# A change to a kernel

A Trainium2 kernel in Tile for eight cores. Each change is traced through the code before it is run; then its result is given, and at the end why.

## The inputs

From the reference program:

~~~python
D_MODEL = 1024
BATCH = 1
SEQ = 2048
DEPTH = 1
CTX_LEN = 256
GRID_W = 64
N_MIXERS = 4
BRANCH_W = D_MODEL // 2
MIX_W = N_MIXERS * BRANCH_W
HEAD_DIM = 64
N_HEADS_A = BRANCH_W // HEAD_DIM
A_CONV = 4
RG_C = 8.0
B_CONV = 3
C_CONV = 31
POOL_WINDOWS = (2, 4, 8, 16)
POOL_GROUP = BRANCH_W // len(POOL_WINDOWS)
N_IN_SLOTS = 11
IN_W = N_IN_SLOTS * BRANCH_W
RMS_EPS = 1e-6
LN_EPS = 1e-5
kernel_name = "hybrid_parallel_group_flow_backbone"
_drawn_inputs = setup_float32
def setup_float32(seed: int = 0) -> dict:
    key = jax.random.key(0)
    ks = jax.random.split(key, 26)
    f32 = jnp.float32
    nrm = lambda k, shape, s: jax.random.normal(k, shape, f32) * s
    u = jax.random.uniform(ks[12], (DEPTH, 2, BRANCH_W), f32, minval=0.9, maxval=0.999)
    pa = u ** (1.0 / RG_C)
    a_lam = jnp.log(pa) - jnp.log1p(-pa)
    return {
        "x": nrm(ks[0], (BATCH, SEQ, D_MODEL), 1.0),
        "c": nrm(ks[1], (BATCH, D_MODEL), 1.0),
        "ctx": nrm(ks[2], (BATCH, CTX_LEN, D_MODEL), 1.0),
        "c_ctx": nrm(ks[3], (D_MODEL,), 1.0),
        "mod_w": nrm(ks[4], (DEPTH, D_MODEL, 3 * D_MODEL), 0.5 * D_MODEL ** -0.5),
        "mod_b": nrm(ks[5], (DEPTH, 3 * D_MODEL), 0.02),
        "norm_g": 1.0 + nrm(ks[6], (DEPTH, D_MODEL), 0.05),
        "w_in": nrm(ks[7], (DEPTH, D_MODEL, IN_W), D_MODEL ** -0.5),
        "w_out": nrm(ks[8], (DEPTH, MIX_W, D_MODEL), MIX_W ** -0.5),
        "a_conv": nrm(ks[9], (DEPTH, 2, A_CONV, BRANCH_W), A_CONV ** -0.5),
        "a_wr": nrm(ks[10], (DEPTH, 2, N_HEADS_A, HEAD_DIM, HEAD_DIM), HEAD_DIM ** -0.5),
        "a_br": nrm(ks[11], (DEPTH, 2, BRANCH_W), 0.1),
        "a_wi": nrm(ks[13], (DEPTH, 2, N_HEADS_A, HEAD_DIM, HEAD_DIM), HEAD_DIM ** -0.5),
        "a_bi": nrm(ks[14], (DEPTH, 2, BRANCH_W), 0.1),
        "a_lam": a_lam,
        "b_conv": nrm(ks[15], (DEPTH, B_CONV, BRANCH_W), B_CONV ** -0.5),
        "c_conv": nrm(ks[16], (DEPTH, C_CONV, BRANCH_W), C_CONV ** -0.5),
        "c_ln_g": 1.0 + nrm(ks[17], (DEPTH, BRANCH_W), 0.05),
        "c_ln_b": nrm(ks[18], (DEPTH, BRANCH_W), 0.02),
        "c_pw": nrm(ks[19], (DEPTH, BRANCH_W, BRANCH_W), BRANCH_W ** -0.5),
        "c_pw_b": nrm(ks[20], (DEPTH, BRANCH_W), 0.02),
        "d_w": nrm(ks[21], (DEPTH, len(POOL_WINDOWS), POOL_GROUP, POOL_GROUP), POOL_GROUP ** -0.5),
        "d_b": nrm(ks[22], (DEPTH, len(POOL_WINDOWS), POOL_GROUP), 0.02),
        "d_scale": 1.0 + nrm(ks[23], (DEPTH, BRANCH_W), 0.1),
        "final_g": 1.0 + nrm(ks[24], (D_MODEL,), 0.05),
    }
def setup_float32(seed=0):
    import zlib
    import numpy as np
    out = dict(_drawn_inputs(seed))
    spreads = {}
    factors = {'ctx': 200.0,
     'a_br': 8.0,
     'a_bi': 5.6,
     'c_ln_g': 22.802,
     'c_ln_b': 55.519,
     'c_pw_b': 41.663,
     'd_b': 8.0,
     'd_scale': 6.321,
     'c_ctx': 2.73}
    for name, (base, spread) in spreads.items():
        noise = np.random.default_rng([zlib.crc32(name.encode()), seed]).standard_normal(out[name].shape)
        drawn = base * np.exp(spread * noise) if base else spread * noise
        out[name] = __import__('jax').numpy.asarray(drawn.astype(out[name].dtype))
    for name, factor in factors.items():
        out[name] = (out[name] * factor).astype(out[name].dtype)
    return out
def setup_inputs():
    return {k: jnp.asarray(v).astype(jnp.bfloat16) for k, v in setup_float32(0).items()}
~~~

## The kernel

This version passes the check below. Parts that the changes do not touch are left out, as marked.

~~~python
import numpy as np
from concourse import mybir
import concourse.bass as bass
from concourse.libnrt import PhysicalAddress, get_dma_mask_from_physical, logical_to_physical_core_id
F32 = mybir.dt.float32
BF = mybir.dt.bfloat16
AF = mybir.ActivationFunctionType
ALU = mybir.AluOpType
ET = mybir.EngineType
GRP = [list(range(8))]
ALL8 = ("core_a", "core_b", "hbm")
W = 512
VA, ZA, BB, BC, BV, ZB, CA, CG, ZC, DV, ZD = range(11)
NP = 4
def input_shard_spec():
    return {
        "x": (None, ALL8, None),
        "ctx": (None, ALL8, None),
        "mod_w": (None, None, ALL8),
        "mod_b": (None, ALL8),
        "a_conv": (None, None, None, ALL8),
        "a_wr": (None, None, ALL8, None, None),
        "a_wi": (None, None, ALL8, None, None),
        "a_br": (None, None, ALL8),
        "a_bi": (None, None, ALL8),
        "a_lam": (None, None, ALL8),
        "b_conv": (None, None, ALL8),
        "c_conv": (None, None, ALL8),
    }
def _pool_inv_counts():
    m = np.zeros((4, 32, 64), np.float32)
    for g, w in enumerate((2, 4, 8, 16)):
        def cnt(n):
            i = np.arange(n)
            return np.clip(i + w // 2, 0, n) - np.clip(i - w // 2, 0, n)
        m[g] = 1.0 / (np.outer(cnt(32), cnt(64)) * 4.0 ** (3 - g))
    return m.reshape(4, 2048)
def kernel(tc, ins, outs):
    nc = tc.nc
    inv_dram = nc.inline_tensor(_pool_inv_counts(), name="pool_inv")
    pid = nc.partition_id()
    with (
        tc.sbuf_pool(name="main", bufs=1) as P,
        tc.sbuf_pool(name="rot", bufs=2) as R2,
        tc.psum_pool(name="ps", bufs=1) as PS,
    ):
        with tc.manual_schedule(engines={ET.PE, ET.Activation, ET.DVE, ET.Pool, ET.SP}):
            _body(tc, nc, ins, outs[0][0], inv_dram, pid, P, R2, PS)
def _body(tc, nc, ins, out, inv_dram, pid, P, R2, PS):
    V, S, G_, T_, SP = nc.vector, nc.scalar, nc.gpsimd, nc.tensor, nc.sync
    def ip(name, shape=(128, 512)):
        return PS.tile(list(shape), F32, name=name, tag="ip", bufs=4)
    def cvp(name, shape=(128, 512)):
        return PS.tile(list(shape), F32, name=name, tag="cv", bufs=4)
    mod_all = P.tile([128, 8, 3, 2], F32, name="mod_all")
    hAB = P.tile([128, 8 * 8 * 288], BF, name="hAB")
    hX = [hAB[:, 4096 * p:4096 * p + 4096].rearrange("p (a r k c) -> p a r k c", a=2, r=8, k=8) for p in range(NP)]
    hXc = hAB[:, 16384:18432].rearrange("p (r k c) -> p r k c", r=8, k=8)
    fin = hAB[:, 0:16384].rearrange("p (r t d) -> p r t d", r=8, t=2)
    x1r = P.tile([128, 8, 256], BF, name="x1r")
    x2r = P.tile([128, 8, 256], BF, name="x2r")
    x3r = P.tile([128, 8, 128], BF, name="x3r")
    xo = P.tile([128, 2, 1024], BF, name="xo")
    xin = ins["x"][0].rearrange("(t p) d -> p t d", p=128)
    SP.dma_start(out=xo[:], in_=xin)
    cv = P.tile([128, 2, 8], BF, name="cv")
    S.preload_act_table_set("silu_and_others")
    S.dma_start(out=cv[:, 0], in_=ins["c"][0].rearrange("(p k) -> p k", k=8))
    rowsA = P.tile([16, 128], BF, name="rowsA")
    V.memset(rowsA[:], 0.0)
    S.dma_start(out=cv[:, 1], in_=ins["c_ctx"][:].rearrange("(p k) -> p k", k=8))
    cx = P.tile([32, 1024], BF, name="cx", tag="cx")
    SP.dma_start(out=cx[:], in_=ins["ctx"][0])
    mw = P.tile([128, 8, 384], BF, name="mw", tag="t8")
    SP.dma_start(out=mw[:], in_=ins["mod_w"][0].rearrange("(p k) n -> p k n", k=8))
    SP.dma_start(out=rowsA[8:11, :], in_=ins["mod_b"][0].rearrange("(r c) -> r c", c=128))
    SP.dma_start(out=rowsA[0:8, :], in_=ins["norm_g"][0].rearrange("(r c) -> r c", c=128))
    SP.dma_start(out=rowsA[11:12, :].rearrange("o (d c) -> o d c", d=2), in_=ins["a_lam"][:])
    idf = P.tile([128, 128], F32, name="idf")
    G_.memset(idf[:], 0.0)
    G_.affine_select(out=idf[:], in_=idf[:], compare_op=ALU.not_equal, fill=1.0,
                     base=0, pattern=[[-1, 128]], channel_multiplier=1)
    rows = P.tile([64, 128], BF, name="rows")
    V.memset(rows[:], 0.0)
    rows2 = P.tile([32, 128], BF, name="rows2")
    V.memset(rows2[:], 0.0)
    ident = P.tile([128, 128], BF, name="ident")
    cst = P.tile([128, 2], F32, name="cst")
    V.memset(cst[:, 0:1], -0.5)
    ss = P.tile([128, 4], F32, name="ss")
    V.memset(ss[:], 1024.0)
    NX, CO, XO = 2320, 4, 268
    V2 = P.tile([128, NX], BF, name="V2", tag="V2")
    V.memset(V2[:, 0:XO], 0.0)
    V.memset(V2[:, XO + 2047:NX], 0.0)
    V.tensor_copy(ident[:], idf[:])
    wr = P.tile([128, 2, 128], BF, name="wr")
    V.memset(wr[:], 0.0)
    Gd = P.tile([128, 48, 32], BF, name="Gd")
    U = P.tile([64, 2080], BF, name="U", tag="U")
    G_.memset(Gd[:], 0.0)
    G_.memset(U[:, 0:16], 0.0)
    G_.memset(U[:, 2062:2080], 0.0)
    win = ins["w_in"][0].rearrange("(k p) (s c) -> p k s c", p=128, s=11)
    def load_w(name, slots, q):
        t = P.tile([128, 8, len(slots), 64], BF, name=name, tag=name)
        for i, sl in enumerate(slots):
            q.dma_start(out=t[:, :, i], in_=win[:, :, sl, bass.ds(pid * 64, 64)])
        return t
    wDA = load_w("wDA", (DV, ZD, ZA, VA), SP)
    coll = tc.collective(replica_groups=GRP, shared_outs=[t[:] for t in (mod_all, hAB, x1r, x2r, x3r)], sems=14)
    with coll as cc:
        s_mod, s_h0, s_h0b, s_h1, s_h2, s_h3, s_hc, s_x1, s_x2, s_x3, *s_fs = cc.sems
        s_f = [s_fs[0:2], s_fs[2:4]]
        s_ha, s_h = [s_h0, s_h0b], [None, s_h1, s_h2, s_h3]
        junkt = P.tile([128, 2, 1024], BF, name="junkt", tag="x1s")
        S.activation(junkt[:, 0], xo[:, 0], AF.Square, accum_out=ss[:, 0:1])
        V.scalar_tensor_tensor(out=junkt[:, 1], in0=xo[:, 1], scalar=1.0, in1=xo[:, 1],
                               op0=ALU.mult, op1=ALU.mult, accum_out=ss[:, 1:2])
        sc = P.tile([128, 8, 2], BF, name="sc")
        S.activation(sc[:].rearrange("p k v -> p v k"), cv[:], AF.Silu)
        S.activation(junkt[0:32, 0], cx[:], AF.Square, accum_out=ss[0:32, 2:3])
        rstd = P.tile([128, 4], F32, name="rstd")
        V.tensor_scalar(out=rstd[:, 0:2], in0=ss[:, 0:2], scalar1=1.0 / 1024, scalar2=1e-6, op0=ALU.mult, op1=ALU.add)
        G_.tensor_tensor(out=rstd[:, 0:2], in0=rstd[:, 0:2], in1=cst[:, 0:1].to_broadcast([128, 2]), op=ALU.pow)
        V.tensor_scalar(out=rstd[:, 2:3], in0=ss[:, 2:3], scalar1=1.0 / 1024, scalar2=1e-6, op0=ALU.mult, op1=ALU.add)
        G_.tensor_tensor(out=rstd[:, 2:3], in0=rstd[:, 2:3], in1=cst[:, 0:1], op=ALU.pow)
        dg = P.tile([128, 3, 128], BF, name="dg")
        for t in range(2):
            V.tensor_scalar_mul(dg[:, t], ident[:], rstd[:, t:t + 1])
        hT = P.tile([128, NP * 2, 8, 32], BF, name="hT", tag="hT")
        hC = P.tile([128, 8, 32], BF, name="hC", tag="hC")
        for q in range(4):
            tp = ip("tp", (128, 2, 256))
            for kk in range(2):
                k = 2 * q + kk
                for t in range(2):
                    T_.matmul(tp[:, kk, t * 128:(t + 1) * 128], lhsT=xo[:, t, k * 128:(k + 1) * 128],
                              rhs=dg[:, t], start=True, stop=True)
            (S.copy if q % 2 else V.tensor_copy)(hT[:, :, 2 * q:2 * q + 2].rearrange("p q k j -> p k q j"),
                                                 tp[:].rearrange("p k (q j) -> p k q j", j=32))
        pcp = cvp("pcp")
        T_.matmul(pcp[:, 0:16], lhsT=rowsA[:], rhs=ident[0:16, 0:16], start=True, stop=True)
        mps = cvp("mps")
        for m in range(3):
            for k in range(8):
                T_.matmul(mps[:, 2 * m:2 * m + 2], lhsT=mw[:, k, m * 128:(m + 1) * 128],
                          rhs=sc[:, k], start=k == 0, stop=k == 7)
        pcA = P.tile([128, 16], F32, name="pcA")
        V.tensor_copy(pcA[:], pcp[:, 0:16])
        mod = P.tile([128, 3, 2], F32, name="mod")
        V.tensor_tensor(out=mod[:], in0=mps[:, 0:6].rearrange("p (m v) -> p m v", v=2),
                        in1=pcA[:, 8:11].unsqueeze(2).to_broadcast([128, 3, 2]), op=ALU.add)
        cc.remote_dma_broadcast_einops(mod_all[:].rearrange("p r m v -> p r (m v)"),
                                       mod[:].rearrange("p m v -> p (m v)"),
# ... lines 156 to 165 left out
        cc.remote_dma_broadcast_einops(hXc, hC[:], remote_sem=s_hc, repeat="R p k c -> S p R k c")
        cc.wait_inc(s_mod, 16, acquire=[mod_all[:]])
        mq = mod_all[:].rearrange("p r m v -> p (r m) v")
        shift = mq[:, 0:8]
        gate = mq[:, 16:24, 0]
        gs = P.tile([128, 8, 2], F32, name="gs")
        V.scalar_tensor_tensor(out=gs[:], in0=mq[:, 8:16], scalar=1.0,
                               in1=pcA[:, 0:8].unsqueeze(2).to_broadcast([128, 8, 2]), op0=ALU.add, op1=ALU.mult)
        shb = P.tile([128, 8, 2], BF, name="shb")
        V.tensor_copy(shb[:], shift)
        bias = P.tile([128, 5, 2], F32, name="bias")
        wva = P.tile([128, 8, 64], BF, name="wva", tag="wva")
        def fold_bias(w, i0, n):
            bp = cvp("bp")
            for i in range(n):
                for k in range(8):
                    T_.matmul(bp[:, 2 * i:2 * i + 2], lhsT=w[:, k, 2 * i:2 * i + 2].rearrange("p s c -> p (s c)"),
                              rhs=shb[:, k], start=k == 0, stop=k == 7)
            V.tensor_copy(bias[:, i0:i0 + n].rearrange("p i v -> p (i v)"), bp[:, 0:2 * n])
        def fold_scale(w):
            for k in range(8):
                V.tensor_scalar_mul(w[:, k], w[:, k], gs[:, k, 0:1])
        fold_bias(wDA, 0, 2)
        V.tensor_tensor(out=wva[:], in0=wDA[:, :, 3], in1=gs[:, :, 1:2].to_broadcast([128, 8, 64]), op=ALU.mult)
        fold_scale(wDA)
        bD, bA, bC, bB1, bB2 = [bias[:, i, 0:1] for i in range(5)]
        LAMC = pcA[:, 11:12]
        spt = P.tile([128, 4], F32, name="spt")
# ... lines 194 to 199 left out
        V.tensor_scalar(out=spt[:, 1:2], in0=LAMC, scalar1=-1.0, scalar2=0.0, op0=ALU.mult, op1=ALU.max)
        V.tensor_scalar(out=sp4, in0=spt[:, 0:1], scalar1=spt[:, 1:2], scalar2=4.0, op0=ALU.add, op1=ALU.mult)
        V.tensor_scalar_mul(nsp4, sp4, -1.0)
        def rows_in(dst, src):
            SP.dma_start(out=dst, in_=src)
        rows_in(rows[20:21, :].rearrange("o (d c) -> o d c", d=2), ins["a_br"][:])
# ... lines 206 to 220 left out
        hold = P.tile([1, 2], BF, name="hold")
        SP.dma_start(out=hold[:], in_=hT[0:1, 7, 7, 30:32])
        wzc = P.tile([128, 8, 512], BF, name="wzc", tag="wo2")
        SP.dma_start(out=wzc[:], in_=ins["w_in"][0, :, ZC * W:(ZC + 1) * W].rearrange("(k p) c -> p k c", p=128))
# ... lines 225 to 231 left out
        inv = P.tile([128, 1024], F32, name="inv")
# ... lines 233 to 235 left out
        cpw = P.tile([128, 4, 512], BF, name="cpw")
        SP.dma_start(out=cpw[:], in_=ins["c_pw"][0].rearrange("(k p) e -> p k e", p=128))
        dw = P.tile([128, 4, 128], BF, name="dw")
        SP.dma_start(out=dw[:], in_=ins["d_w"][0].rearrange("g p e -> p g e"))
        fg = P.tile([128, 1024], BF, name="fg")
        SP.dma_start(out=fg[:], in_=ins["final_g"][:].unsqueeze(0).to_broadcast([128, 1024]))
        def seq(ap, p):
            return ap.rearrange("p (r q j) -> p r q j", q=4, j=64)[:, :, p]
        def proj(wt, i, p, a=None):
            ps = ip("ipj", (128, 8, 64))
            x = hX[p].rearrange("p a r k c -> p r k a c")
            for k in range(8):
                lw = wt[:, k, 2 * i:2 * i + 2].rearrange("p s c -> p (s c)")
                if a is None:
                    T_.matmul(ps[:].rearrange("p r (a c) -> p r a c", a=2), lhsT=lw, rhs=x[:, :, k],
                              start=k == 0, stop=k == 7)
                else:
                    T_.matmul(ps[:, :, 32 * a:32 * a + 32], lhsT=lw, rhs=x[:, :, k, a], start=k == 0, stop=k == 7)
            return ps
        V12 = P.tile([128, 2, 48, 32], F32, name="V12", tag="V12")
        dvb = P.tile([128, 16, 64], BF, name="dvb")
        x2s = P.tile([128, 8, 256], BF, name="x2s")
        x2f = x2s[:].rearrange("p s j -> p (s j)")
        sza = P.tile([64, 2048], BF, name="sza", tag="sza")
        def D_piece(p, a=None):
            ps = proj(wDA, 0, p, a)
            c = slice(0, 64) if a is None else slice(32 * a, 32 * a + 32)
            for e in range(2) if a is None else (a,):
                o = Gd[64 * e:64 * e + 64, 8:40].rearrange("p (r q) c -> p r q c", q=4)[:, :, p]
                S.copy(o, ps[0:64, :, 32 * e:32 * e + 32])
            S.activation(seq(x2f[64:128], p)[:, :, c], ps[64:128, :, c], AF.Silu, bias=bD[64:128])
        def A_piece(p, a=None):
            ps = proj(wDA, 1, p, a)
            c = slice(0, 64) if a is None else slice(32 * a, 32 * a + 32)
            S.activation(seq(sza[:], p)[:, :, c], ps[0:64, :, c], AF.Silu, bias=bA[0:64])
            V.tensor_scalar_add(seq(V2[64:128, XO:XO + 2048], p)[:, :, c], ps[64:128, :, c], bA[64:128])
            V.tensor_scalar_add(seq(V2[0:64, XO - 1:XO + 2047], p)[:, :, c], ps[64:128, :, c], bA[64:128])
        ones = P.tile([128, 128], BF, name="ones")
        V.memset(ones[:], 1.0)
        avg = P.tile([128, 128], BF, name="avg")
        V.memset(avg[:], 1.0 / 512)
        i64 = P.tile([128, 64], BF, name="i64")
        V.tensor_add(i64[:], idf[:, 0:64], idf[:, 64:128])
        i32 = P.tile([128, 32], BF, name="i32")
        V.tensor_add(i32[:], i64[:, 0:32], i64[:, 32:64])
        LNG, LNB, PWB, DB, DS, BCV = 64, 68, 72, 76, 80, 84
        BR, BI, ACV, CCV = 20, 21, 26, 30
        pc = P.tile([128, 96], F32, name="pc")
        hbr = P.tile([128, 2], F32, name="hbr")
        cA = P.tile([128, 4, 64], BF, name="cA")
        cC = P.tile([128, 16, 32], BF, name="cC")
        dgg = P.tile([128, 8, 128], BF, name="dgg", tag="uT")
        gbc = P.tile([128, 1024], BF, name="gbc")
        def gate_row():
            for hh in range(2):
                gp = cvp("gp")
                for k in range(4):
                    T_.matmul(gp[:, k * 128:(k + 1) * 128], lhsT=ones[:], rhs=dgg[:, hh * 4 + k], start=True, stop=True)
                S.copy(gbc[:, hh * 512:hh * 512 + 512], gp[:])
        def consts():
            pcq = cvp("pcq")
            T_.matmul(pcq[:, 0:64], lhsT=rows[:], rhs=ident[0:64, 0:64], start=True, stop=True)
            V.tensor_copy(pc[:, 0:64], pcq[:, 0:64])
            V.tensor_scalar_mul(hbr[:], pc[:, BR:BR + 2], 0.5)
            for j in range(4):
                V.tensor_scalar(out=cA[:, j], in0=i64[:], scalar1=pc[:, ACV + j:ACV + 1 + j], scalar2=0.5,
                                op0=ALU.mult, op1=ALU.mult)
        def consts_c():
            hcw = P.tile([128, 16], F32, name="hcw")
            V.tensor_scalar_mul(hcw[:], pc[:, CCV:CCV + 16], 0.5)
            V.tensor_tensor(out=cC[:], in0=i32[:].unsqueeze(1).to_broadcast([128, 16, 32]),
                            in1=hcw[:].unsqueeze(2).to_broadcast([128, 16, 32]), op=ALU.mult)
        H12 = P.tile([128, 2, 16, 80], F32, name="H12", tag="H12")
# ... lines 309 to 314 left out
        for p in range(NP):
            if p == 0:
                for a in range(2):
                    cc.wait_inc(s_ha[a], 16, acquire=[hX[0][:, a]])
                    D_piece(0, a)
                    A_piece(0, a)
            else:
                cc.wait_inc(s_h[p], 16, acquire=[hX[p]])
                D_piece(p)
                A_piece(p)
# ... lines 325 to 333 left out
        hbc = P.tile([128, 1], F32, name="hbc")
        V.tensor_scalar_mul(hbc[:], bC, 0.5)
        cc.wait_inc(s_hc, 16, acquire=[hXc])
        psc = cvp("psc", (128, 8, 32))
        for k in range(8):
# ... lines 339 to 343 left out
        szc = P.tile([128, 4, 256], BF, name="szc")
        def zc_own(h):
            zp = cvp("zp", (128, 2, 256))
            for m in range(2):
                for k in range(8):
                    T_.matmul(zp[:, m], lhsT=wzc[:, k, (2 * h + m) * 128:(2 * h + m + 1) * 128], rhs=hT[:, :, k],
                              start=k == 0, stop=k == 7)
            yield
            S.activation(szc[:, 2 * h:2 * h + 2], zp[:], AF.Silu)
            yield
        d1 = G_.snap((pid + 6) // 8)
        d2 = G_.snap(((pid + 4) // 8) * 2)
        d4 = G_.snap(((pid + 2) // 8) * 4)
        def step(dst, src, ax, lo, hi, d):
            n = hi - lo
            if d is None:
                a, b = slice(lo - 1, hi - 1), slice(lo, hi)
            else:
                a, b = bass.ds(lo - d, n), bass.ds(lo + d, n)
            if ax == 0:
                G_.tensor_add(dst[:, lo:hi], src[:, a], src[:, b])
            else:
                G_.tensor_add(dst[:, :, lo:hi], src[:, :, a], src[:, :, b])
        va_, vb_ = V12[:, 0], V12[:, 1]
        def pool_v():
            step(va_, Gd, 0, 1, 47, None)
            step(vb_, va_, 0, 2, 46, d1)
            step(va_, vb_, 0, 4, 44, d2)
            step(vb_, va_, 0, 8, 40, d4)
        def relayout(dst, src, c0):
            for rh in range(2):
                for ch in range(2):
                    SP.dma_start(out=dst[64 * rh:64 * rh + 64, :, c0 + 32 * ch:c0 + 32 + 32 * ch],
                                 in_=src[64 * ch:64 * ch + 64, 8 + 16 * rh:24 + 16 * rh, :])
        av = P.tile([128, 2304], F32, name="av", tag="av")
        bv = P.tile([128, 2304], BF, name="bv", tag="bv")
        tx = P.tile([128, 2, 2304], BF, name="tx", tag="tx")
        ti, xcb = tx[:, 0], tx[:, 1]
        yb = P.tile([128, 2304], BF, name="yb", tag="yb")
        chunks = [(0, 256, CO, 256)] + [(256 + 512 * j, 512, XO, 2048) for j in range(4)]
        def A_conv(i):
            j0, n, base, T = chunks[i]
            t0 = j0 if i == 0 else j0 - 256
            xp = cvp("xp")
            for s in range(2):
                c0 = base + t0 - 3 + 2 * s
                T_.matmul(xp[0:64, 0:n], lhsT=cA[:, s], rhs=V2[:, c0:c0 + n], start=s == 0, stop=s == 1)
                c0 = base + T - 1 - t0 + 2 * s
                T_.matmul(xp[64:128, 0:n], lhsT=cA[:, 2 + s], rhs=V2[:, c0:c0 - n:-1], start=s == 0, stop=s == 1)
            yield
            V.tensor_copy(xcb[:, j0:j0 + n], xp[:, 0:n])
            yield
        def A_gate(i):
            j0, n, base, T = chunks[i]
            js = slice(j0, j0 + n)
            rp = cvp("rp")
            T_.matmul(rp[:, 0:n], lhsT=wr[:, 0], rhs=xcb[:, js], start=True, stop=True)
            igp = cvp("igp")
            T_.matmul(igp[:, 0:n], lhsT=wr[:, 1], rhs=xcb[:, js], start=True, stop=True)
            yield
            S.activation(av[:, js], rp[:, 0:n], AF.Tanh, bias=hbr[:, 0:1])
            S.activation(ti[:, js], igp[:, 0:n], AF.Tanh, bias=hbr[:, 1:2])
            S.activation(bv[:, js], av[:, js], AF.Tanh, scale=sp4, bias=sp4)
            V.scalar_tensor_tensor(out=ti[:, js], in0=ti[:, js], scalar=1.0, in1=xcb[:, js], op0=ALU.add, op1=ALU.mult)
            yield
        a2s = {}
        def A_exp(i):
            j0, n, base, T = chunks[i]
            js = slice(j0, j0 + n)
            S.activation(av[:, js], av[:, js], AF.Exp, scale=nsp4, bias=nsp4)
            a2 = P.tile([128, 512], F32, name="a2", tag="a2", bufs=5)
            a2s[i] = a2
            S.activation(a2[:, 0:n], av[:, js], AF.Square)
            V.scalar_tensor_tensor(out=a2[:, 0:n], in0=a2[:, 0:n], scalar=1.0, in1=bv[:, js], op0=ALU.add, op1=ALU.mult)
        def A_sqrt(i):
            n = chunks[i][1]
            S.activation(a2s[i][:, 0:n], a2s[i][:, 0:n], AF.Sqrt)
        def A_scan(i):
            j0, n, base, T = chunks[i]
            js = slice(j0, j0 + n)
            V.tensor_mul(a2s[i][:, 0:n], a2s[i][:, 0:n], ti[:, js])
            V.tensor_tensor_scan(out=yb[:, js], data0=av[:, js], data1=a2s[i][:, 0:n],
                                 initial=0.0 if i == 0 else yb[:, j0 - 1:j0], op0=ALU.mult, op1=ALU.add)
        ys = yb[:, 256:2304]
        x1s = P.tile([128, 8, 256], BF, name="x1s", tag="x1s")
        x1f = x1s[:].rearrange("p s j -> p (s j)")
        def A_out(j):
            yp = cvp("yp")
            T_.matmul(yp[0:64], lhsT=ident[:, 0:64], rhs=ys[:, 512 * j:512 * j + 512], start=True, stop=False)
            c0 = 2047 - 512 * j
            rv = ys[:, c0:c0 - 512:-1] if c0 >= 512 else ys[:, c0::-1]
            T_.matmul(yp[0:64], lhsT=ident[:, 64:128], rhs=rv, start=False, stop=True)
            yield
            V.tensor_mul(x1f[0:64, 512 * j:512 * j + 512], yp[0:64], sza[:, 512 * j:512 * j + 512])
            yield
        def C_piece(p):
            ps = proj(wC, 0, p)
            yield
            tg = R2.tile([64, 8, 64], BF, name="tg")
            S.activation(tg[:], ps[64:128], AF.Tanh, scale=0.5, bias=hbc[64:128])
            V.tensor_scalar_add(tg[:], tg[:], 1.0)
            V.scalar_tensor_tensor(out=seq(U[:, 15:15 + 2048], p), in0=ps[0:64], scalar=bC[0:64], in1=tg[:],
                                   op0=ALU.add, op1=ALU.mult)
            yield
        U4 = P.tile([128, 2, 2076], BF, name="U4", tag="t8")
        x3s = P.tile([128, 8, 128], BF, name="x3s")
        def C_spread():
            for s in range(4):
                for g in range(2):
                    SP.dma_start(out=U4[s * 32:(s + 1) * 32, g], in_=U[g * 32:(g + 1) * 32, s:s + 2076])
        def C_conv(q):
            up = cvp("up", (128, 4, 128))
            for m in range(8):
                for h in range(2):
                    for g in range(2):
                        l0 = h * 64 + g * 32
                        c0 = q * 1024 + h * 128 + 4 * m
                        rhs = U4[:, g, c0:c0 + 896].rearrange("p (r j) -> p r j", j=128)[:, 0::2]
                        T_.matmul(up[l0:l0 + 32], lhsT=cC[:, g * 8 + m], rhs=rhs, start=m == 0, stop=m == 7,
                                  tile_position=(0, l0))
            S.copy(x3s[:, 4 * q:4 * q + 4], up[:])
        tbz = P.tile([128, 2, 8, 64], BF, name="tbz")
        def B1_piece(p):
            ps = proj(wB, 0, p)
            yield
            tb = R2.tile([64, 8, 64], BF, name="tb")
            V.tensor_scalar_add(tb[:], ps[64:128], bB1[64:128])
            V.scalar_tensor_tensor(out=seq(Pb[:, 1:2049], p), in0=ps[0:64], scalar=bB1[0:64], in1=tb[:],
                                   op0=ALU.add, op1=ALU.mult)
            yield
        def B_conv(j):
            bp = cvp("bp")
            for s in range(3):
                T_.matmul(bp[64:128], lhsT=cB[:, s], rhs=Pb[:, 512 * j + s:512 * j + s + 512],
                          start=s == 0, stop=s == 2, tile_position=(0, 64))
            S.copy(x1f[64:128, 512 * j:512 * j + 512], bp[64:128])
        def B2_piece(p):
            ps = proj(wB, 1, p)
            yield
            o = tbz[64:128, p % 2]
            S.activation(o, ps[0:64], AF.Silu, bias=bB2[0:64])
            V.scalar_tensor_tensor(out=o, in0=ps[64:128], scalar=bB2[64:128], in1=o, op0=ALU.add, op1=ALU.mult)
            V.tensor_mul(seq(x1f[64:128], p), seq(x1f[64:128], p), o)
            yield
        wod = ins["w_out"][0]
        wo = [None] * 4
        def load_wo(i, tag):
            wo[i] = P.tile([128, 4, 1024], BF, name="wo%d" % i, tag=tag)
            if i >= 2:
                SP.dma_start(out=wo[i][:], in_=wod[512 * i:512 * i + 512].rearrange("(k p) e -> p k e", p=128))
            else:
                for s in range(2):
                    SP.dma_start(out=wo[i][64 * s:64 * s + 64],
                                 in_=wod[512 * s + 256 * i:512 * s + 256 * i + 256].rearrange("(r c) e -> c r e", c=64))
        def gate_wo(i, e=V, bs=range(4)):
            for b in bs:
                e.tensor_mul(wo[i][:, b], wo[i][:, b], gbc[:])
        S.preload_act_table_set("exp_and_others")
        relayout(dvb, Gd, 0)
        pool_v()
        relayout(hb_, vb_, 8)
        step(ha_, hb_, 1, 1, 79, None)
        step(hb_, ha_, 1, 2, 78, d1)
        step(ha_, hb_, 1, 4, 76, d2)
        step(hb_, ha_, 1, 8, 72, d4)
        G_.tensor_mul(ha_[:, :, 8:72], hb_[:, :, 8:72], inv[:].rearrange("p (r c) -> p r c", c=64))
        for rh in range(2):
            l = slice(64 * rh, 64 * rh + 64)
            G_.tensor_tensor(out=x2f[0:64, 1024 * rh:1024 * rh + 1024].rearrange("p (r c) -> p r c", c=64),
                             in0=ha_[l, :, 8:72], in1=dvb[l], op=ALU.subtract)
        cp = [C_piece(p) for p in range(4)]
        av_ = [A_conv(i) for i in range(5)]
        ag = [A_gate(i) for i in range(5)]
        b1 = [B1_piece(p) for p in range(4)]
        b2 = [B2_piece(p) for p in range(4)]
        zo = [zc_own(h) for h in range(2)]
        ao = [A_out(j) for j in range(4)]
        Pb = P.tile([64, 2050], BF, name="Pb", tag="Pb")
        V.memset(Pb[:, 0:1], 0.0)
        V.memset(Pb[:, 2049:2050], 0.0)
        def run(*gens):
            for g in gens:
                next(g)
# ... lines 527 to 551 left out
        run(ag[4], b1[1])
        pcr = cvp("pcr")
        T_.matmul(pcr[:, 0:32], lhsT=rows2[:], rhs=ident[0:32, 0:32], start=True, stop=True)
        A_exp(3)
        A_exp(4)
        run(b1[2], b1[2])
        V.tensor_copy(pc[:, 64:96], pcr[:, 0:32])
        cB = P.tile([64, 3, 64], BF, name="cB")
        for j in range(3):
            V.tensor_scalar_mul(cB[:, j], i64[0:64], pc[0:64, BCV + j:BCV + 1 + j])
        for i in range(5):
            A_sqrt(i)
# ... lines 564 to 569 left out
        C_conv(1)
        cc.remote_dma_broadcast_einops(x2r[:], x2s[:], remote_sem=s_x2, rearrange="R p (S a) c -> S p (R a) c")
        cc.wait_inc(s_x2, 16, acquire=[x2r[:]])
        cc.remote_dma_broadcast_einops(x3r[:], x3s[:], remote_sem=s_x3, rearrange="R p (S a) c -> S p (R a) c")
        cc.wait_inc(s_x3, 16, acquire=[x3r[:]])
        run(zo[0], zo[1])
        A_scan(2)
        for j in range(4):
            B_conv(j)
        A_scan(3)
        run(zo[0], zo[1])
        A_scan(4)
        load_wo(3, "V12")
        uT = P.tile([128, 4, 256], BF, name="uT", tag="uT")
        x3v = x3r[:].rearrange("p (g e) t -> p g e t", e=2)
        for e in range(2):
            for h in range(2):
                SP.dma_start(out=uT[64 * e:64 * e + 64, :, h * 128:h * 128 + 128], in_=x3v[64 * h:64 * h + 64, :, e])
        pT = P.tile([128, 4, 256], BF, name="pT", tag="wC")
        szd = P.tile([128, 4, 256], BF, name="szd", tag="hT")
        x2v = x2r[:].rearrange("p (g e) t -> p g e t", e=2)
        for e in range(2):
            SP.dma_start(out=pT[64 * e:64 * e + 64], in_=x2v[0:64, :, e])
            SP.dma_start(out=szd[64 * e:64 * e + 64], in_=x2v[64:128, :, e])
        load_wo(2, "wo2")
        load_wo(0, "av")
        load_wo(1, "tx")
        gate_wo(3, G_)
        run(b2[0], b2[0])
        mp = cvp("mp")
        for k in range(4):
            T_.matmul(mp[:, 0:256], lhsT=avg[:], rhs=uT[:, k], start=k == 0, stop=k == 3)
        uc = P.tile([128, 4, 256], F32, name="uc", tag="U")
        V.tensor_tensor(out=uc[:], in0=uT[:], in1=mp[:, 0:256].unsqueeze(1).to_broadcast([128, 4, 256]), op=ALU.subtract)
        usq = P.tile([128, 4, 256], BF, name="usq", tag="cx")
        S.activation(usq[:], uc[:], AF.Square)
        run(b2[1], b2[1])
        run(ao[0], ao[1])
        vp = cvp("vp")
        for t in range(2):
            for k in range(4):
                T_.matmul(vp[:, t:t + 1], lhsT=usq[:, k, t * 128:t * 128 + 128], rhs=avg[:, 0:1], start=k == 0, stop=k == 3)
        lr = P.tile([128, 2], F32, name="lr")
        V.tensor_scalar_add(lr[:], vp[:, 0:2], 1e-5)
        G_.tensor_tensor(out=lr[:], in0=lr[:], in1=cst[:, 0:1].to_broadcast([128, 2]), op=ALU.pow)
        gate_wo(2, G_)
        run(ao[0], ao[1])
        onesf = P.tile([128, 128], F32, name="onesf", tag="hC")
        V.memset(onesf[:], 1.0)
        dbs = P.tile([128, 4], F32, name="dbs")
        V.tensor_mul(dbs[:], pc[:, DB:DB + 4], pc[:, DS:DS + 4])
        run(ao[2], ao[3])
        dgl = P.tile([128, 2, 128], F32, name="dgl", tag="wva")
        for t in range(2):
            V.tensor_scalar_mul(dgl[:, t], idf[:], lr[:, t:t + 1])
        run(ao[2], ao[3])
        run(b2[2])
        lb = cvp("lb")
        for t in range(2):
            T_.matmul(lb[:, t * 128:t * 128 + 128], lhsT=onesf[:], rhs=dgl[:, t], start=True, stop=True)
        run(b2[2])
        V.tensor_tensor(out=uc[:], in0=uc[:], in1=lb[:, 0:256].unsqueeze(1).to_broadcast([128, 4, 256]), op=ALU.mult)
        catD = P.tile([128, 4, 256], BF, name="catD", tag="sza")
        tqs = []
        for h in range(2):
            dp = cvp("dp", (128, 2, 256))
            for gg in range(2):
                g = 2 * h + gg
                T_.matmul(dp[:, gg], lhsT=dw[:, g], rhs=pT[:, g], start=True, stop=True)
            for gg in range(2):
                g = 2 * h + gg
                tq = P.tile([128, 256], BF, name="tq", tag="tq", bufs=4)
# ... lines 642 to 644 left out
        for g in range(4):
            V.tensor_mul(catD[:, g], tqs[g][:], szd[:, g])
        su = P.tile([128, 4, 256], BF, name="su", tag="uT")
        run(b2[3])
        for k in range(4):
            S.activation(su[:, k], uc[:, k], AF.Silu, scale=pc[:, LNG + k:LNG + 1 + k], bias=pc[:, LNB + k:LNB + 1 + k])
        cc.remote_dma_broadcast_einops(x1r[:], x1s[:], remote_sem=s_x1, rearrange="R p (S a) c -> S p (R a) c")
        cc.wait_inc(s_x1, 16, acquire=[x1r[:]])
        ops = {}
        for t in range(2):
            for dh in range(2):
                ops[t, dh] = ip("op")
                T_.matmul(ops[t, dh][:], lhsT=ident[:], rhs=xo[:, t, dh * 512:dh * 512 + 512], start=True, stop=False)
        def outp(t, dh, lhs, w, last=False):
            T_.matmul(ops[t, dh][:], lhsT=lhs[:, t * 128:t * 128 + 128], rhs=w[:, dh * 512:dh * 512 + 512],
                      start=False, stop=last)
        def out_d(t):
            for dh in range(2):
                for g in range(4):
                    outp(t, dh, catD[:, g], wo[3][:, g])
        def out_c(t):
            for dh in range(2):
                for g in range(4):
                    outp(t, dh, catC[:, g], wo[2][:, g])
        gate_wo(0)
        out_d(0)
        catC = P.tile([128, 4, 256], BF, name="catC", tag="cx")
        for m in range(4):
            yq = cvp("yq")
            for k in range(4):
                T_.matmul(yq[:, 0:256], lhsT=cpw[:, k, m * 128:(m + 1) * 128], rhs=su[:, k], start=k == 0, stop=k == 3)
            V.scalar_tensor_tensor(out=catC[:, m], in0=yq[:, 0:256], scalar=pc[:, PWB + m:PWB + 1 + m],
                                   in1=szc[:, m], op0=ALU.add, op1=ALU.mult)
        gate_wo(1)
        out_c(0)
        fo = P.tile([128, 2, 1024], BF, name="fo", tag="V2")
        j3 = P.tile([128, 2, 512], BF, name="j3", tag="dvb")
        fs = P.tile([128, 2, 4], F32, name="fs")
        for t in range(2):
            for dh in range(2):
                for r in range(8):
                    outp(t, dh, x1r[:, r], wo[r // 4][:, r % 4], last=r == 7)
                if t == 0 and dh == 1:
                    out_d(1)
                    out_c(1)
                S.activation(j3[:, dh], ops[t, dh][:], AF.Square, accum_out=fs[:, t, dh:dh + 1])
            V.tensor_add(fs[:, t, 2:3], fs[:, t, 0:1], fs[:, t, 1:2])
            V.tensor_scalar(out=fs[:, t, 2:3], in0=fs[:, t, 2:3], scalar1=1.0 / 1024, scalar2=1e-6,
                            op0=ALU.mult, op1=ALU.add)
            G_.tensor_tensor(out=fs[:, t, 3:4], in0=fs[:, t, 2:3], in1=cst[:, 0:1], op=ALU.pow)
            for dh in range(2):
                ds_ = slice(dh * 512, dh * 512 + 512)
                V.scalar_tensor_tensor(out=fo[:, t, ds_], in0=ops[t, dh][:], scalar=fs[:, t, 3:4], in1=fg[:, ds_],
                                       op0=ALU.mult, op1=ALU.mult)
            ov = out.rearrange("(r t p) d -> p r t d", t=2, p=128)
            for arm in tc.SwitchCoreId([ET.Pool, ET.SP], n=256):
                rank = arm.logical % 8
                if rank:
                    dst = logical_to_physical_core_id(arm.logical - rank, arm.node_id_4, trn_type="TRN2")
                    pa = PhysicalAddress.from_phys(dst)
                    for dh in range(2):
                        ds_ = slice(dh * 512, dh * 512 + 512)
                        cc.remote_dma(fin[:, rank, t, ds_], fo[:, t, ds_], remote_sem=s_f[t][dh], pid=pa.pnc,
                                      routing_id=pa.rid, dma_engine_mask=get_dma_mask_from_physical(arm.pa.phys, dst))
                else:
                    total = 0
                    for r in range(1, 8):
                        src = logical_to_physical_core_id(arm.logical + r, arm.node_id_4, trn_type="TRN2")
                        total += bin(get_dma_mask_from_physical(src, arm.pa.phys)).count("1")
                    SP.dma_start(out=ov[:, 0, t], in_=fo[:, t])
                    for dh in range(2):
                        ds_ = slice(dh * 512, dh * 512 + 512)
                        cc.wait_inc(s_f[t][dh], total, acquire=[fin[:, 1:8, t, ds_]])
                        SP.dma_start(out=ov[:, 1:8, t, ds_], in_=fin[:, 1:8, t, ds_])
~~~

## The check

Each version is built for the chip and then run in the instruction-level simulator with its race detector on. The run must end, and the outputs must be finite and agree with the reference within bounds. A version can fail by a data race, a semaphore race, a deadlock, NaN or inf, wrong values, a read of memory that it has not written, or a refusal by the build. The simulator fills memory that was never written with NaN and refuses most reads of bytes that still belong to an earlier tile. Tile gives a tile its slot at its first write; tiles of one tag take their slots in the order in which the code first writes them, while other ready work may be reordered; a deadlock over slots is found when the kernel is built.

## Change 1, to the kernel above

~~~diff
--- before.py
+++ after.py
@@ -56,7 +56,7 @@
     hAB = P.tile([128, 8 * 8 * 288], BF, name="hAB")
     hX = [hAB[:, 4096 * p:4096 * p + 4096].rearrange("p (a r k c) -> p a r k c", a=2, r=8, k=8) for p in range(NP)]
     hXc = hAB[:, 16384:18432].rearrange("p (r k c) -> p r k c", r=8, k=8)
-    fin = hAB[:, 0:16384].rearrange("p (r t d) -> p r t d", r=8, t=2)
+    fin = hAB[:, 0:16384].rearrange("p (r u d) -> p r u d", r=8, u=4)
     x1r = P.tile([128, 8, 256], BF, name="x1r")
     x2r = P.tile([128, 8, 256], BF, name="x2r")
     x3r = P.tile([128, 8, 128], BF, name="x3r")
@@ -87,6 +87,7 @@
     ident = P.tile([128, 128], BF, name="ident")
     cst = P.tile([128, 2], F32, name="cst")
     V.memset(cst[:, 0:1], -0.5)
+    V.memset(cst[:, 1:2], 512e-6)
     ss = P.tile([128, 4], F32, name="ss")
     V.memset(ss[:], 1024.0)
     NX, CO, XO = 2320, 4, 268
@@ -108,10 +109,10 @@
             q.dma_start(out=t[:, :, i], in_=win[:, :, sl, bass.ds(pid * 64, 64)])
         return t
     wDA = load_w("wDA", (DV, ZD, ZA, VA), SP)
-    coll = tc.collective(replica_groups=GRP, shared_outs=[t[:] for t in (mod_all, hAB, x1r, x2r, x3r)], sems=14)
+    coll = tc.collective(replica_groups=GRP, shared_outs=[t[:] for t in (mod_all, hAB, x1r, x2r, x3r)], sems=18)
     with coll as cc:
         s_mod, s_h0, s_h0b, s_h1, s_h2, s_h3, s_hc, s_x1, s_x2, s_x3, *s_fs = cc.sems
-        s_f = [s_fs[0:2], s_fs[2:4]]
+        s_f = [s_fs[0:2], s_fs[2:4], s_fs[4:6], s_fs[6:8]]
         s_ha, s_h = [s_h0, s_h0b], [None, s_h1, s_h2, s_h3]
         junkt = P.tile([128, 2, 1024], BF, name="junkt", tag="x1s")
         S.activation(junkt[:, 0], xo[:, 0], AF.Square, accum_out=ss[:, 0:1])
@@ -427,14 +428,21 @@
         ys = yb[:, 256:2304]
         x1s = P.tile([128, 8, 256], BF, name="x1s", tag="x1s")
         x1f = x1s[:].rearrange("p s j -> p (s j)")
-        def A_out(j):
+        def A_out(jp):
             yp = cvp("yp")
-            T_.matmul(yp[0:64], lhsT=ident[:, 0:64], rhs=ys[:, 512 * j:512 * j + 512], start=True, stop=False)
-            c0 = 2047 - 512 * j
-            rv = ys[:, c0:c0 - 512:-1] if c0 >= 512 else ys[:, c0::-1]
-            T_.matmul(yp[0:64], lhsT=ident[:, 64:128], rhs=rv, start=False, stop=True)
-            yield
-            V.tensor_mul(x1f[0:64, 512 * j:512 * j + 512], yp[0:64], sza[:, 512 * j:512 * j + 512])
+            for e in range(2):
+                c = 1024 * jp + 512 * e
+                T_.matmul(yp[64 * e:64 * e + 64], lhsT=ident[:, 0:64], rhs=ys[:, c:c + 512], start=True, stop=False,
+                          tile_position=(0, 64 * e))
+            for e in range(2):
+                c0 = 2047 - 1024 * jp - 512 * e
+                rv = ys[:, c0:c0 - 512:-1] if c0 >= 512 else ys[:, c0::-1]
+                T_.matmul(yp[64 * e:64 * e + 64], lhsT=ident[:, 64:128], rhs=rv, start=False, stop=True,
+                          tile_position=(0, 64 * e))
+            yield
+            for e in range(2):
+                c = 1024 * jp + 512 * e
+                V.tensor_mul(x1f[0:64, c:c + 512], yp[64 * e:64 * e + 64], sza[:, c:c + 512])
             yield
         def C_piece(p):
             ps = proj(wC, 0, p)
@@ -471,12 +479,16 @@
             V.scalar_tensor_tensor(out=seq(Pb[:, 1:2049], p), in0=ps[0:64], scalar=bB1[0:64], in1=tb[:],
                                    op0=ALU.add, op1=ALU.mult)
             yield
-        def B_conv(j):
+        def B_conv(jp):
             bp = cvp("bp")
             for s in range(3):
-                T_.matmul(bp[64:128], lhsT=cB[:, s], rhs=Pb[:, 512 * j + s:512 * j + s + 512],
-                          start=s == 0, stop=s == 2, tile_position=(0, 64))
-            S.copy(x1f[64:128, 512 * j:512 * j + 512], bp[64:128])
+                for e in range(2):
+                    c = 1024 * jp + 512 * e + s
+                    T_.matmul(bp[64 - 64 * e:128 - 64 * e], lhsT=cB[:, s], rhs=Pb[:, c:c + 512],
+                              start=s == 0, stop=s == 2, tile_position=(0, 64 - 64 * e))
+            for e in range(2):
+                c = 1024 * jp + 512 * e
+                S.copy(x1f[64:128, c:c + 512], bp[64 - 64 * e:128 - 64 * e])
         def B2_piece(p):
             ps = proj(wB, 1, p)
             yield
@@ -517,7 +529,7 @@
         b1 = [B1_piece(p) for p in range(4)]
         b2 = [B2_piece(p) for p in range(4)]
         zo = [zc_own(h) for h in range(2)]
-        ao = [A_out(j) for j in range(4)]
+        ao = [A_out(j) for j in range(2)]
         Pb = P.tile([64, 2050], BF, name="Pb", tag="Pb")
         V.memset(Pb[:, 0:1], 0.0)
         V.memset(Pb[:, 2049:2050], 0.0)
@@ -574,8 +586,8 @@
         cc.wait_inc(s_x3, 16, acquire=[x3r[:]])
         run(zo[0], zo[1])
         A_scan(2)
-        for j in range(4):
-            B_conv(j)
+        B_conv(0)
+        B_conv(1)
         A_scan(3)
         run(zo[0], zo[1])
         A_scan(4)
@@ -618,11 +630,9 @@
         V.memset(onesf[:], 1.0)
         dbs = P.tile([128, 4], F32, name="dbs")
         V.tensor_mul(dbs[:], pc[:, DB:DB + 4], pc[:, DS:DS + 4])
-        run(ao[2], ao[3])
         dgl = P.tile([128, 2, 128], F32, name="dgl", tag="wva")
         for t in range(2):
             V.tensor_scalar_mul(dgl[:, t], idf[:], lr[:, t:t + 1])
-        run(ao[2], ao[3])
         run(b2[2])
         lb = cvp("lb")
         for t in range(2):
@@ -650,22 +660,30 @@
             S.activation(su[:, k], uc[:, k], AF.Silu, scale=pc[:, LNG + k:LNG + 1 + k], bias=pc[:, LNB + k:LNB + 1 + k])
         cc.remote_dma_broadcast_einops(x1r[:], x1s[:], remote_sem=s_x1, rearrange="R p (S a) c -> S p (R a) c")
         cc.wait_inc(s_x1, 16, acquire=[x1r[:]])
-        ops = {}
-        for t in range(2):
-            for dh in range(2):
-                ops[t, dh] = ip("op")
-                T_.matmul(ops[t, dh][:], lhsT=ident[:], rhs=xo[:, t, dh * 512:dh * 512 + 512], start=True, stop=False)
-        def outp(t, dh, lhs, w, last=False):
-            T_.matmul(ops[t, dh][:], lhsT=lhs[:, t * 128:t * 128 + 128], rhs=w[:, dh * 512:dh * 512 + 512],
-                      start=False, stop=last)
+        ops = []
+        for u in range(4):
+            op = ip("op")
+            ops.append(op)
+            for h in range(2):
+                T_.matmul(op[64 * h:64 * h + 64], lhsT=ident[:, 64 * (u % 2):64 * (u % 2) + 64],
+                          rhs=xo[:, u // 2, h * 512:h * 512 + 512], start=True, stop=False, tile_position=(0, 64 * h))
+        def outp(u, lhs, w, last=False):
+            for h in range(2):
+                T_.matmul(ops[u][64 * h:64 * h + 64], lhsT=lhs[:, u * 64:u * 64 + 64], rhs=w[:, h * 512:h * 512 + 512],
+                          start=False, stop=last, tile_position=(0, 64 * h))
         def out_d(t):
-            for dh in range(2):
+            for u in (2 * t, 2 * t + 1):
                 for g in range(4):
-                    outp(t, dh, catD[:, g], wo[3][:, g])
+                    outp(u, catD[:, g], wo[3][:, g])
         def out_c(t):
-            for dh in range(2):
+            for u in (2 * t, 2 * t + 1):
                 for g in range(4):
-                    outp(t, dh, catC[:, g], wo[2][:, g])
+                    outp(u, catC[:, g], wo[2][:, g])
+        fgq = P.tile([128, 512], BF, name="fgq", tag="dvb")
+        pair = P.tile([128, 128], F32, name="pair", tag="V2")
+        for h in range(2):
+            V.tensor_scalar_mul(fgq[64 * h:64 * h + 64], fg[64 * h:64 * h + 64, 512 * h:512 * h + 512], 32.0)
+            V.tensor_add(pair[:, 64 * h:64 * h + 64], idf[:, 0:64], idf[:, 64:128])
         gate_wo(0)
         out_d(0)
         catC = P.tile([128, 4, 256], BF, name="catC", tag="cx")
@@ -677,42 +695,47 @@
                                    in1=szc[:, m], op0=ALU.add, op1=ALU.mult)
         gate_wo(1)
         out_c(0)
-        fo = P.tile([128, 2, 1024], BF, name="fo", tag="V2")
-        j3 = P.tile([128, 2, 512], BF, name="j3", tag="dvb")
-        fs = P.tile([128, 2, 4], F32, name="fs")
-        for t in range(2):
-            for dh in range(2):
-                for r in range(8):
-                    outp(t, dh, x1r[:, r], wo[r // 4][:, r % 4], last=r == 7)
-                if t == 0 and dh == 1:
-                    out_d(1)
-                    out_c(1)
-                S.activation(j3[:, dh], ops[t, dh][:], AF.Square, accum_out=fs[:, t, dh:dh + 1])
-            V.tensor_add(fs[:, t, 2:3], fs[:, t, 0:1], fs[:, t, 1:2])
-            V.tensor_scalar(out=fs[:, t, 2:3], in0=fs[:, t, 2:3], scalar1=1.0 / 1024, scalar2=1e-6,
-                            op0=ALU.mult, op1=ALU.add)
-            G_.tensor_tensor(out=fs[:, t, 3:4], in0=fs[:, t, 2:3], in1=cst[:, 0:1], op=ALU.pow)
-            for dh in range(2):
-                ds_ = slice(dh * 512, dh * 512 + 512)
-                V.scalar_tensor_tensor(out=fo[:, t, ds_], in0=ops[t, dh][:], scalar=fs[:, t, 3:4], in1=fg[:, ds_],
-                                       op0=ALU.mult, op1=ALU.mult)
-            ov = out.rearrange("(r t p) d -> p r t d", t=2, p=128)
+        j3 = P.tile([128, 512], BF, name="j3", tag="bv")
+        fs = P.tile([128, 4, 2], F32, name="fs")
+        ov = out.rearrange("(r u t) (h d) -> u h t r d", u=4, t=64, h=2)
+        def finish(u):
+            sp_ = cvp("sp")
+            T_.matmul(sp_[:, 0:1], lhsT=pair[:], rhs=cst[:, 1:2], start=True, stop=False)
+            S.activation(j3[:], ops[u][:], AF.Square, accum_out=fs[:, u, 0:1])
+            yield
+            T_.matmul(sp_[:, 0:1], lhsT=pair[:], rhs=fs[:, u, 0:1], start=False, stop=True)
+            G_.tensor_tensor(out=fs[:, u, 1:2], in0=sp_[:, 0:1], in1=cst[:, 0:1], op=ALU.pow)
+            V.scalar_tensor_tensor(out=fin[:, 0, u], in0=ops[u][:], scalar=fs[:, u, 1:2], in1=fgq[:],
+                                   op0=ALU.mult, op1=ALU.mult)
             for arm in tc.SwitchCoreId([ET.Pool, ET.SP], n=256):
                 rank = arm.logical % 8
                 if rank:
                     dst = logical_to_physical_core_id(arm.logical - rank, arm.node_id_4, trn_type="TRN2")
                     pa = PhysicalAddress.from_phys(dst)
-                    for dh in range(2):
-                        ds_ = slice(dh * 512, dh * 512 + 512)
-                        cc.remote_dma(fin[:, rank, t, ds_], fo[:, t, ds_], remote_sem=s_f[t][dh], pid=pa.pnc,
-                                      routing_id=pa.rid, dma_engine_mask=get_dma_mask_from_physical(arm.pa.phys, dst))
+                    cc.remote_dma(fin[:, rank, u], fin[:, 0, u], remote_sem=s_f[u][rank // 4], pid=pa.pnc,
+                                  routing_id=pa.rid, dma_engine_mask=get_dma_mask_from_physical(arm.pa.phys, dst))
                 else:
-                    total = 0
-                    for r in range(1, 8):
-                        src = logical_to_physical_core_id(arm.logical + r, arm.node_id_4, trn_type="TRN2")
-                        total += bin(get_dma_mask_from_physical(src, arm.pa.phys)).count("1")
-                    SP.dma_start(out=ov[:, 0, t], in_=fo[:, t])
-                    for dh in range(2):
-                        ds_ = slice(dh * 512, dh * 512 + 512)
-                        cc.wait_inc(s_f[t][dh], total, acquire=[fin[:, 1:8, t, ds_]])
-                        SP.dma_start(out=ov[:, 1:8, t, ds_], in_=fin[:, 1:8, t, ds_])
+                    for f in range(2):
+                        total = 0
+                        for r in range(max(1, 4 * f), 4 * f + 4):
+                            src = logical_to_physical_core_id(arm.logical + r, arm.node_id_4, trn_type="TRN2")
+                            total += bin(get_dma_mask_from_physical(src, arm.pa.phys)).count("1")
+                        cc.wait_inc(s_f[u][f], total, acquire=[fin[:, max(1, 4 * f):4 * f + 4, u]])
+                        for h in range(2):
+                            SP.dma_start(out=ov[u, h, :, 4 * f:4 * f + 4], in_=fin[64 * h:64 * h + 64, 4 * f:4 * f + 4, u])
+            yield
+        fin_ = [finish(u) for u in range(4)]
+        def out_x(u, prev=None):
+            for r in range(8):
+                if r == 4 and prev is not None:
+                    run(prev)
+                outp(u, x1r[:, r], wo[r // 4][:, r % 4], last=r == 7)
+            run(fin_[u])
+        out_x(0)
+        out_x(1, fin_[0])
+        out_d(1)
+        run(fin_[1])
+        out_c(1)
+        out_x(2)
+        out_x(3, fin_[2])
+        run(fin_[3])
~~~

### Trace

1. The diff, hunk by hunk.
 - `fin` is now viewed as `"p (r u d) -> p r u d", r=8, u=4`, over the same 16384 elements of `hAB`.
 - `cst[:, 1:2]` gets `512e-6`.
 - `sems` goes from 14 to 18, and `s_f` becomes four pairs.
 - `A_out(jp)` and `B_conv(jp)` put two 512-column chunks into the two partition halves of one `cv` tile. `ao` has two entries, and the calls shrink to match.
 - `ops` becomes four `ip` tiles, each holding 64 tokens with one D half per partition half.
 - `fgq` takes tag `dvb`, `pair` takes tag `V2`, and `j3` moves to tag `bv`.
 - The tail becomes the generator `finish(u)`, with a new `cv` tile `sp_`, an fp32 matmul pair, a Pool `pow`, a write into `fin[:, 0, u]`, remote DMAs and output DMAs.
 - `out_x` drives the generators.

2. Semaphores. The unpacking names 10: `s_mod`, `s_h0`, `s_h0b`, `s_h1`, `s_h2`, `s_h3`, `s_hc`, `s_x1`, `s_x2`, `s_x3`. That leaves 18 - 10 = 8 for `s_fs`, and the slices 0:2, 2:4, 4:6, 6:8 use each once. Sender rank 1 to 3 uses `[u][0]` and rank 4 to 7 uses `[u][1]`. The receiver at f=0 sums r in `range(1, 4)`, and at f=1 r in `range(4, 8)`. The sets match, and each semaphore is waited once per u.

3. `fin` size. 8 * 4 * 512 = 16384, the whole slice. For rank 0, f=0 reads `fin[:, 0:4, u]`, whose r=0 part the local DVE writes, while the acquire names 1:4. The local part is an ordinary tracked dependency from `V.scalar_tensor_tensor(out=fin[:, 0, u], ...)`.
 Could a remote write land on `hX` data that rank 0 still reads? A sender reaches `finish` only through matmuls on `x1r`, hence after `cc.wait_inc(s_x1, 16, ...)`, which needs rank 0's own `x1s`. That data comes after rank 0's `b2` projections over `hX`. The other printed `hX` readers are placed earlier in the same PE program, and PE matmuls complete in order, so this closes.

4. `A_out`. For jp=0, e=0: c=0, c0=2047, reversed slice 2047 down to 1536. For e=1: c=512, c0=1535. For jp=1, e=1: c=1536, c0=511, so `ys[:, 511::-1]`, 512 columns. Output partitions 0:64 and 64:128 match `tile_position` (0,0) and (0,64).
 Does the second `start=True` clear the first half's bits? The Trainium skill's PSUM page confines the zero region to the written 32-partition quadrants, so quadrants 2 and 3 leave 0 and 1 alone. Each multiply takes one PSUM input and one SBUF input. Two `run(ao[0], ao[1])` calls remain and each generator has two yields, so all four chunks are written before the x1 broadcast.

5. `B_conv`. For jp=0, s=0, e=0 the output is `bp[64:128]` at column 64; for e=1 it is `bp[0:64]` at column 0. The largest column is 1024+512+2+512 = 2050, the width of `Pb`. The copies land in `x1f[64:128, c:c+512]` for c = 0, 512, 1024, 1536. All four are covered, and the interleaved groups sit in different quadrants.

6. `ops`. For u=3: `ident[:, 64:128]`, `xo[:, 1, ...]`, so tokens 192 to 255. `lhs[:, 192:256]` agrees. Four `ip` tiles fill the four buffers of the tag, one 2 KiB bank each. Partition 64h+i holds token i, half h. `ov` splits the row as `(r u t)` with 4 * 64 = 256 rows per rank, and `ov[u, h, :, 4f:4f+4]` is [64, 4, 512], matching the source slice.

7. Scale arithmetic. `pair[k, m]` is 1 where k and m agree modulo 64, so it sums both halves. The constant gives 2 * 512e-6 = 1024 * 1e-6. Then (sum + 1024e-6)^-0.5 times 32 equals the mean-square normalisation, and `fgq` holds 32 times the gain for its half. The numbers come out as intended. `pair` and `cst` are both F32, so the operand types of the small matmul agree.

8. Tags. `fgq` is 1024 bytes in the slot of `dvb` (2048 bytes), `pair` is 512 in the slot of `V2` (4640), and `j3` is 1024 in the slot of `bv` (4608). The last printed readers of `dvb`, `V2` and `bv` are the pool subtract, `A_conv` and `A_exp`, all written earlier.

9. Generator trips. `out_x(0)` runs the first stage of `fin_[0]`; `out_x(1, fin_[0])` at r=4 runs its second, then the first of `fin_[1]`. `run(fin_[1])` finishes that one. The same holds for 2 and 3. Each has two yields and two `next` calls, so no StopIteration arises.

10. Operand legality inside `finish`. `sp_ = cvp("sp")`, and `cvp` returns `PS.tile(...)` from `tc.psum_pool`, so `sp_` lies in PSUM. The matmuls write it legally. The next line is `G_.tensor_tensor(out=fs[:, u, 1:2], in0=sp_[:, 0:1], in1=cst[:, 0:1], op=ALU.pow)`, with `G_ = nc.gpsimd`.
 Is there a copy to SBUF between? None: `in0` is the PSUM tile itself. The earlier uses of this op read `rstd`, `lr` and, in the old tail, `fs`, all from SBUF pool `P`; for `lr` the DVE first moved `vp` out of PSUM with `V.tensor_scalar_add`. The removed `V.tensor_scalar` on `fs` did the preparing in SBUF, and its replacement leaves the sum in PSUM. The Trainium skill's PSUM page states that GpSimd has no PSUM read port and that an op with a PSUM operand fails the back end's verifier ("GPSIMD Instructions cannot access PSUM"). The engine is named explicitly, so it is not chosen by the builder.

11. Weighing. Semaphores, indices, zero regions and arithmetic all close. The Pool `pow` reading `sp_` is illegal on every schedule and for each u from 0 to 3, and it is met while the kernel is being built, before any simulated run. The forecast is a refusal by the build over that operand.

Verdict before the run: the build refuses it (chance of passing: 3 in 100).

### Result

The version was refused by the build.

~~~text
ValueError: I-1221 (InstTensorTensor): ins[0], tensor 'sp_1209', is in PSUM, which the Pool engine (nc.gpsimd) cannot read or write, and the compiler refuses it. Issue this instruction on nc.vector or nc.scalar, or give it a tensor in SBUF
~~~

## Trying a fix

Step 10 already found this fault: instruction I-1221 is the Pool `pow` in `finish`, and its `ins[0]`, tensor `sp_1209`, is the `in0=sp_[:, 0:1]` taken from `cvp`. A DVE copy into `fs[:, u, 1:2]` supplies the missing SBUF operand.

~~~diff
--- before.py
+++ after.py
@@ -705,5 +705,6 @@
             yield
             T_.matmul(sp_[:, 0:1], lhsT=pair[:], rhs=fs[:, u, 0:1], start=False, stop=True)
-            G_.tensor_tensor(out=fs[:, u, 1:2], in0=sp_[:, 0:1], in1=cst[:, 0:1], op=ALU.pow)
+            V.tensor_copy(fs[:, u, 1:2], sp_[:, 0:1])
+            G_.tensor_tensor(out=fs[:, u, 1:2], in0=fs[:, u, 1:2], in1=cst[:, 0:1], op=ALU.pow)
             V.scalar_tensor_tensor(out=fin[:, 0, u], in0=ops[u][:], scalar=fs[:, u, 1:2], in1=fgq[:],
                                    op0=ALU.mult, op1=ALU.mult)
~~~

DVE may read PSUM, and the in-place Pool `pow` then sees only `fs` and `cst`, both in SBUF, as `rstd` and `lr` already do. The copy writes column 1 while the matmul reads column 0, adds no tile and keeps the values. What remains is a fault the early refusal hid, in the column-tiled accumulation, the semaphores or the sends from `fin[:, 0, u]`; the printed code shows none, so passing is likely. Chance of passing: 82 in 100.

The patched version passed the check.

The run confirms that one DVE copy into SBUF is enough for the check; the patched version was not run on a chip. The patch cures the fault and keeps the whole change. It adds only one DVE copy before each `pow`. No other printed Pool instruction has a PSUM operand. The column-tiled halves and reused tags passed together; no run tested them alone.

## Why change 1 failed

The message and the Trainium skill's page on PSUM give the same rule: GpSimd can neither read nor write PSUM. The old tail kept its sums in SBUF through `accum_out=fs[...]`, `V.tensor_add` and `V.tensor_scalar`, so its `pow` met only SBUF operands. The change placed the two D halves of a token on different partitions, summed them with a matmul, and dropped that stage.

On a chip. The build refuses this version, so no program exists and nothing reaches a chip.

The trace in hindsight. The forecast was right. Step 10 decided it, by asking for a copy between the matmul and the `pow` and finding none.

Recounted: 18 - 10 = 8 semaphores; 8 * 4 * 512 = 16384 elements; 1024 + 512 + 2 + 512 = 2050, which is the exclusive end of the slice, so the largest column that `B_conv` reads is 2049 and not 2050 as step 5 says, and the slice still fits the 2050 columns of `Pb`; 2 * 512e-6 = 1024e-6; slots of 2048, 4640 and 4608 bytes.

The refusal alone settles none of steps 2 to 9. The patched version keeps those lines and passes, which supports them together under the check: the packed halves, the scale arithmetic, the reused tags and the generator order.

To carry over. When a change replaces a reduction by a matmul, check which engine issues the next reader of the result: a `nc.gpsimd` operand that used to lie in SBUF may now be a PSUM tile, which GpSimd cannot access.
